# Transformer block pair with several attention forms and gated MLPs

A Trainium2 kernel in raw Bass, and a series of changes to it. Each change is traced through the code, then its result is given.

The kernel keeps a residual of 512 tokens by 1024 features in `X` and streams its weights in 1024-column chunks through the four slots of `RAW`. ACT rounds each dense chunk into `WH`, DVE subtracts to get the remainder `WL`, and PE multiplies high and low parts in three products with `mm3`. Projections and attention scores land in the eight PSUM banks `B[0]` to `B[7]`, and ACT and DVE carry them through the shared tiles `T[0]` to `T[11]`, several of which alternate by `n % 2`. Each engine runs its own program, and only semaphores order them: `Event.mark` adds one when an instruction completes, `wait` holds an engine until a count is reached, and `Chain.done` makes an engine wait for its own last instruction.

## The inputs

The reference program's inputs, by name, type and shape:

~~~text
x: float32 [1, 512, 1024]
c: float32 [1, 1024]
positions: int32 [1, 512]
w_ada: float32 [1, 1024, 3072]
b_ada: float32 [1, 3072]
g_pre: float32 [1, 1024]
g_post: float32 [1, 1024]
w_in: float32 [1, 1024, 3864]
w_out: float32 [1, 1024, 1024]
cmp_pe_k: float32 [1, 32, 64]
cmp_w1_k: float32 [1, 2048, 256]
cmp_w2_k: float32 [1, 256, 64]
cmp_pe_v: float32 [1, 32, 64]
cmp_w1_v: float32 [1, 2048, 256]
cmp_w2_v: float32 [1, 256, 64]
p_2: float32 [1, 1, 512, 256]
g_ffn1_pre_2: float32 [1, 1024]
g_ffn1_post_2: float32 [1, 1024]
w_ffn1_gate_2: float32 [1, 1024, 2816]
w_ffn1_up_2: float32 [1, 1024, 2816]
w_ffn1_down_2: float32 [1, 2816, 1024]
g_mix_pre_2: float32 [1, 1024]
g_mix_post_2: float32 [1, 1024]
w_in_2: float32 [1, 1024, 3072]
g_out_sb_2: float32 [1, 512]
g_out_ch_2: float32 [1, 512]
rel_bias_2: float32 [1, 8, 257]
w_out_2: float32 [1, 1024, 1024]
g_ffn2_pre_2: float32 [1, 1024]
g_ffn2_post_2: float32 [1, 1024]
w_ffn2_gate_2: float32 [1, 1024, 2816]
w_ffn2_up_2: float32 [1, 1024, 2816]
w_ffn2_down_2: float32 [1, 2816, 1024]
w_ple_proj_2: float32 [1, 256, 1024]
w_ple_gate_2: float32 [1, 1024, 1024]
g_ple_post_2: float32 [1, 1024]
~~~

## The kernel

This version passes the check below. Parts that the changes do not touch are left out, as marked.

~~~python
from contextlib import ExitStack
import numpy as np
import concourse.bass as bass
from concourse import mybir
P = 128
SEQ = 512
DM = 1024
KT = DM // P
TT = SEQ // P
HD = 64
NH = 8
FF = 2816
FT = FF // P
PLE = 256
NC = 31
HID = 256
EPS = 1e-6
NEG = -1e30
SCALE = HD ** -0.5
PI = float(np.nextafter(np.float32(np.pi), np.float32(0)))
TWO_PI = 2 * np.pi
ROUND = 1.5 * 2.0 ** 23
TWO_PI_PARTS = (6.28125, 0.0019350051879882812, TWO_PI - 6.28125 - 0.0019350051879882812)
# ... lines 24 to 27 left out
ALU = mybir.AluOpType
ACT = mybir.ActivationFunctionType
AX = mybir.AxisListType
D_P1, D_P2, D_F1, D_D1, D_P5, D_P6, D_F2, D_D2, D_PL = 0, 32, 40, 84, 108, 132, 140, 184, 208
N_DENSE = 218
ADA1, ADA2 = 16, 8
N_CHUNK = N_DENSE + ADA1 + ADA2
ADA_GATE_C = ADA1 + 32
RAW_SLOTS = 4
SPLIT_SLOTS = 2
ROT, TOK, GATE, CMP = "rot", "tok", "gate", "cmp"
P1_KIND = [ROT] * 8 + [TOK] * 4 + [GATE] * 4 + [ROT] * 4 + [CMP] * 2 + [ROT] * 2 + [TOK] * 4 + [GATE] * 4
def stream_index(d):
    return d + ADA1 + (ADA2 if d >= 32 else 0)
def build(nc, a):
    with ExitStack() as ctx:
        base = nc.sbuf_base
        base = (base + 63) // 64 * 64
        KB = 1024
        OFF_X = base
        OFF_U = OFF_X + 16 * KB
        OFF_RAW = OFF_U + 32 * KB
        OFF_WH = OFF_RAW + 16 * KB
        OFF_WL = OFF_WH + 8 * KB
        OFF_H = OFF_WL + 8 * KB
        OFF_T = OFF_H + 96 * KB
        OFF_S = OFF_T + 24 * KB
        def at(name, off, shape, dt=F32):
            return nc.alloc_sbuf_tensor_at(name, shape, dt, offset=off)
        X = at("X", OFF_X, [P, KT, SEQ])
        RG = at("RG", OFF_X, [P, 2, 4, SEQ])
        UH = at("UH", OFF_U, [P, KT, SEQ], F32R)
        UL = at("UL", OFF_U + 16 * KB, [P, KT, SEQ], F32R)
        W1 = at("W1", OFF_U, [P, 2, 16, HID])
        Y_U = at("Y_U", OFF_U, [P, KT, SEQ])
        RAW = at("RAW", OFF_RAW, [P, RAW_SLOTS, 1024])
        WH = at("WH", OFF_WH, [P, SPLIT_SLOTS, 1024], F32R)
        WL = at("WL", OFF_WL, [P, SPLIT_SLOTS, 1024], F32R)
        def hb(name, kb, shape, dt=F32):
            return at(name, OFF_H + kb * KB, shape, dt)
        HH = hb("HH", 0, [P, FT, SEQ], F32R)
        HL = hb("HL", 44, [P, FT, SEQ], F32R)
        QRH, QRL = hb("QRH", 0, [P, 4, SEQ], F32R), hb("QRL", 8, [P, 4, SEQ], F32R)
        KRH, KRL = hb("KRH", 16, [P, 4, SEQ], F32R), hb("KRL", 24, [P, 4, SEQ], F32R)
        VRH, VRL = hb("VRH", 32, [P, 4, SEQ], F32R), hb("VRL", 40, [P, 4, SEQ], F32R)
        DECAY = hb("DECAY", 48, [P, NH, SEQ])
        QNH, QNL = hb("QNH", 64, [P, 4, SEQ], F32R), hb("QNL", 72, [P, 4, SEQ], F32R)
        KNH, KNL = hb("KNH", 80, [P, 2, SEQ], F32R), hb("KNL", 84, [P, 2, SEQ], F32R)
        VNH, VNL = hb("VNH", 88, [P, 4, 256], F32R), hb("VNL", 92, [P, 4, 256], F32R)
        Y_H = hb("Y_H", 0, [P, KT, SEQ])
        ACC = hb("ACC", 0, [P, TT, SEQ])
        SCB = hb("SCB", 8, [P, TT, NH, 32])
        PTC = hb("PTC", 12, [P, TT, 2, P])
# ... lines 81 to 83 left out
        BD = hb("BD", 21, [P, 2, 4, HD])
        KCF = hb("KCF", 23, [P, 4, 32])
        KCH, KCL = hb("KCH", 24, [P, 32], F32R), hb("KCL", 25, [P, 32], F32R)
        QAH, QAL = hb("QAH", 0, [P, 4, SEQ], F32R), hb("QAL", 8, [P, 4, SEQ], F32R)
        KAH, KAL = hb("KAH", 16, [P, 4, SEQ], F32R), hb("KAL", 24, [P, 4, SEQ], F32R)
        VAH, VAL = hb("VAH", 32, [P, 4, SEQ], F32R), hb("VAL", 40, [P, 4, SEQ], F32R)
        QBH, QBL = hb("QBH", 48, [P, 4, SEQ], F32R), hb("QBL", 56, [P, 4, SEQ], F32R)
        KBH, KBL = hb("KBH", 64, [P, 4, SEQ], F32R), hb("KBL", 72, [P, 4, SEQ], F32R)
        VBH, VBL = hb("VBH", 80, [P, 4, SEQ], F32R), hb("VBL", 88, [P, 4, SEQ], F32R)
        MBH, MBL = hb("MBH", 16, [P, 4, SEQ], F32R), hb("MBL", 24, [P, 4, SEQ], F32R)
        MAH = at("MAH", OFF_U, [P, 4, SEQ], F32R)
        MAL = at("MAL", OFF_U + 8 * KB, [P, 4, SEQ], F32R)
        BIAS = at("BIAS", OFF_U + 16 * KB, [P, NH, SEQ])
        SPH = at("SPH", OFF_U, [P, 2048], F32R)
        SPL = at("SPL", OFF_U + 8 * KB, [P, 2048], F32R)
        EP = hb("EP", 0, [P, KT, SEQ])
        YE = hb("YE", 32, [P, KT, SEQ])
        T = [at(f"T{n}", OFF_T + n * 2 * KB, [P, SEQ]) for n in range(12)]
        FC = [at(f"FC{n}", OFF_T + (4 + 2 * n) * 2 * KB, [P, 16, 2, NC]) for n in range(2)]
        AH = [at(f"AH{n}", OFF_T + (8 + n) * 2 * KB, [P, SEQ], F32R) for n in range(2)]
        AL = [at(f"AL{n}", OFF_T + (10 + n) * 2 * KB, [P, SEQ], F32R) for n in range(2)]
        POSI = at("POSI", OFF_T + 11 * 2 * KB, [P, SEQ], I32)
        TM = at("TM", OFF_T + 4 * 2 * KB, [P, 4, P])
        PLT = at("PLT", OFF_T, [P, 2, SEQ])
        PTH = at("PTH", OFF_T + 4 * KB, [P, 2, SEQ], F32R)
        PTL = at("PTL", OFF_T + 8 * KB, [P, 2, SEQ], F32R)
        top = [OFF_S]
        def small(name, shape, dt=F32):
            n = int(np.prod(shape[1:])) * (2 if dt == BF16 else 4)
            t = at(name, top[0], shape, dt)
            top[0] += (n + 31) // 32 * 32
            return t
        CONST = small("CONST", [P, 3, P])
        IDENT, SWAP, ONES = CONST[:, 0, :], CONST[:, 1, :], CONST[:, 2, :]
        TRI = small("TRI", [P, 2, P], F32R)
        IDB = small("IDB", [P, P], BF16)
        MASKB = small("MASKB", [P, 2, P], BF16)
        CMASK = small("CMASK", [P, 2, TT, 32])
        COLS = small("COLS", [P, 4])
        VECS = small("VECS", [P, 80])
        MOD = small("MOD", [P, 24])
        GS = small("GS", [P, 8])
        SC = small("SC", [P, 8])
        GC = small("GC", [P, 8])
        GLS = small("GLS", [P, TT, 24])
        PE2 = small("PE2", [P, 2, 32])
        HIDT = small("HIDT", [P, 2, 2, 62])
        RT = small("RT", [P, TT])
        STAT = small("STAT", [P, 8, NH])
        NMAX = small("NMAX", [P, 4])
        SUMS = small("SUMS", [P, 3, NH])
        assert top[0] <= nc.sbuf_usable_end, (top[0], nc.sbuf_usable_end)
        V_C, V_BADA, V_GPRE, V_GPOST = 0, 8, 32, 40
# ... lines 137 to 139 left out
        B = [nc.alloc_psum_tensor(f"B{n}", [P, SEQ], F32) for n in range(8)]
        def sem(name):
            return ctx.enter_context(nc.semaphore(name))
# ... lines 143 to 149 left out
            def __init__(self, eng, name):
                self.eng, self.sem, self.n = eng, sem(name), 0
            def done(self, ins):
                self.n += 1
                ins.then_inc(self.sem, 1)
                self.eng.wait_ge(self.sem, self.n)
        class Event:
            def __init__(self, name):
                self.sem, self.n = sem(name), 0
            def mark(self, ins):
                self.n += 1
                ins.then_inc(self.sem, 1)
                return ins
        def wait(eng, s, value):
            if value > 0:
                eng.wait_ge(s.sem if isinstance(s, Event) else s, value)
        uses, last = {}, {}
        def use(phase, index, bank, event, value):
            uses[phase, index] = (bank, last.get(bank))
            last[bank] = (event, value)
        def plan_banks():
# ... lines 171 to 193 left out
            for m in range(8):
                use("pg", m, m % 4, E["pl_s"], m + 1)
        def mm3(out, lh, ll, rh, rl, start, stop):
            nc.tensor.matmul(out, lh, rh, start=start, stop=False)
            nc.tensor.matmul(out, lh, rl, start=False, stop=False)
            return nc.tensor.matmul(out, ll, rh, start=False, stop=stop)
        E = {n: Event(n) for n in (
# ... lines 201 to 211 left out
        NSA = {n: Event("nsa_" + n) for n in "s max exp tr hi lo pv".split()}
        BAND = {n: Event("band_" + n) for n in "s max exp tr hi lo pv".split()}
        SBN = {n: Event("sbn_" + n) for n in "sq std y tr hi lo".split()}
        BDN = {n: Event("bdn_" + n) for n in "sq std y tr hi lo".split()}
# ... lines 216 to 218 left out
        ROT_HI = ([(QRH[:, j, :], 1.0) for j in range(4)] + [(KRH[:, j, :], 1.0) for j in range(4)]
                  + [(QNH[:, j, :], SCALE) for j in range(4)] + [(KNH[:, j, :], 1.0) for j in range(2)])
        ROT_LO = ([QRL[:, j, :] for j in range(4)] + [KRL[:, j, :] for j in range(4)]
# ... lines 222 to 226 left out
        def sb_slot(h, kj):
            return 1536 if kj == 0 else (h % 2) * 768 + {3: 0, 2: P, 1: 3 * P}[kj]
        def nsa_unit(i, kind, h):
            g, j, L = h // 4, h % 4, (i + 1) * P
            rows, cols = slice(64 * g, 64 * g + 64), slice(i * P, (i + 1) * P)
            o = slice(kind * P + g * HD, kind * P + (g + 1) * HD)
            return {"L": L, "e": 2 * i + kind, "q": (QNH[rows, j, cols], QNL[rows, j, cols]),
                    "k": (KNH[rows, kind, 0:L], KNL[rows, kind, 0:L]), "mask": MASKB[:, 0, :], "bias": None,
                    "v": lambda b: (VNH[:, b, o], VNL[:, b, o])}
        def band_unit(i, h):
            L = (i + 1) * P
            rows, cols = slice(64 * (h % 2), 64 * (h % 2) + 64), slice(i * P, (i + 1) * P)
            o = slice(h * HD, (h + 1) * HD)
            return {"L": L, "e": i, "q": (QBH[rows, h // 2, cols], QBL[rows, h // 2, cols]),
                    "k": (KBH[rows, h // 2, 0:L], KBL[rows, h // 2, 0:L]), "mask": MASKB[:, 1, :],
                    "bias": BIAS[:, h, SEQ - L:SEQ], "v": lambda b: (VBH[:, b, o], VBL[:, b, o])}
        plan_banks()
        NSA_UNITS = [nsa_unit(i, kind, h) for i in range(TT) for kind in range(2) for h in range(NH)]
        BAND_UNITS = [band_unit(i, h) for i in range(TT) for h in range(NH)]
        block = ctx.enter_context(nc.Block())
        @block.sync
        def _(sp):
            def load(c, slot):
                sp.dma_start(RAW[:, slot, :], a["stream"][c]).then_inc(raw_here[slot], 16)
            for k in range(2):
                sp.dma_start(X[:, 4 * k:4 * k + 4, :],
# ... lines 253 to 264 left out
            for k in range(KT):
                wait(sp, x_new, 32 + k + 1)
                sp.dma_start(a["out"][k * P:(k + 1) * P], X[:, k, :]).then_inc(out_done, 16)
            sp.wait_ge(out_done, 16 * KT)
        @block.gpsimd
        def _(pool):
            def fetch(dst, src, s):
                pool.dma_start(dst, src).then_inc(s, 16)
# ... lines 273 to 291 left out
            def add_to_residual(b):
                for k in range(KT):
                    wait(pool, E["u_t"], 8 * b + k + 1)
                    x_new.mark(nc.gpsimd.tensor_tensor(X[:, k, :], X[:, k, :], T[10 + k % 2][:, :], ALU.add))
# ... lines 296 to 304 left out
            def drop_later(tile, done):
                done.mark(nc.gpsimd.affine_select(out=tile[:, 0:P], in_=tile[:, 0:P], pattern=[[1, P]],
                                                  compare_op=ALU.is_gt, fill=0.0, base=0, channel_multiplier=-1))
            for n in range(32 + 2):
                if n < 32:
                    wait(pool, E["sb_sp"], n + 1)
                    drop_later(T[2 + n % 2], E["sb_spm"])
                if n >= 2:
# ... lines 313 to 321 left out
        def _(act):
            chain = Chain(act, "act_chain")
            def f(out, in_, func, **kw):
                return nc.scalar.activation(out, in_, func, **kw)
            def hi_of_weights(d):
                act.wait_ge(raw_here[d % 4], 16 * (stream_index(d) // 4 + 1))
                if d >= 2:
                    act.wait_ge(mm, d - 1)
                f(WH[:, d % 2, :], RAW[:, d % 4, :], ACT.Copy).then_inc(w_hi, 1)
            def squares(src, s, k, first=8):
                wait(act, E["x_stats"], 8 * s + k - 1)
                return E["x_sq"].mark(f(T[first + k % 2][:, :], src, ACT.Square))
            def rms(s, bank, tile):
                wait(act, E["x_stats"], 8 * s + 8)
                E["x_rms"].mark(f(tile[:, :], bank[:, :], ACT.Sqrt, scale=1.0 / DM, bias=EPS))
            act.wait_ge(const_here, 16 * 7)
            E["silu_c"].mark(f(SC[:, :], VECS[:, V_C:V_C + 8], ACT.Silu))
            act.wait_ge(x_here, 32)
# ... lines 340 to 374 left out
            for u in range(32):
                L = SEQ - P * (u % 4)
# ... lines 377 to 393 left out
            def softmax_units(units, tag, evacuated, finish):
                N = len(units)
                for n in range(N + 6):
                    if n < N:
                        L, e, h = units[n]["L"], units[n]["e"], n % NH
                        wait(act, tag["max"], n + 1)
                        wait(act, tag["tr"], n - 1)
                        if h == 0:
                            wait(act, evacuated, e - 2)
                        tag["exp"].mark(f(T[n % 2][:, 0:L], B[4 + n % 2][:, 0:L], ACT.Exp,
                                          bias=NMAX[:, n % 4:n % 4 + 1], accum_out=SUMS[:, e % 3, h:h + 1]))
                    if 1 <= n <= N:
                        L = units[n - 1]["L"]
                        wait(act, tag["tr"], n)
                        wait(act, tag["pv"], n - 2)
                        tag["hi"].mark(f(AH[(n - 1) % 2][:, 0:L], B[6 + (n - 1) % 2][:, 0:L], ACT.Copy))
                    finish(n)
            def nsa_finish(n):
                if n >= 19 and (n - 19) % 16 == 0:
                    i = (n - 19) // 16
                    wait(act, at_m, i + 1)
                    at_hi.mark(f(UH[:, 4:8, i * P:(i + 1) * P], TM[:, :, :], ACT.Copy))
            softmax_units(NSA_UNITS, NSA, nsa_ev, nsa_finish)
            hi_of_weights(32)
            hi_of_weights(33)
            def project_out(phase, d0, s, Y):
                for m in range(8):
                    hi_of_weights(d0 + m + 2)
                    act.wait_ge(mm, d0 + m + 1)
                    bank = B[uses[phase, m][0]]
                    f(Y[:, m, :], bank[:, :], ACT.Copy)
                    squares(bank[:, :], s, m)
                rms(s, B[4], T[7])
            def prepare(b, s, scale):
# ... lines 428 to 435 left out
            def mlp_up(d0, n0):
                c4 = (d0 + 24) // 4
                with act.Fori(0, 11) as i:
                    for j in range(4):
                        nxt = (j + 2) % 4
                        act.wait_ge(raw_here[nxt], i * 16 + 16 * (c4 + 1 + (j >= 2)))
                        act.wait_ge(mm, i * 4 + (d0 + j + 1))
                        f(WH[:, j % 2, :], RAW[:, nxt, :], ACT.Copy).then_inc(w_hi, 1)
                        if j % 2 == 0:
                            act.wait_ge(f_g, i * 2 + (n0 + j // 2 + 1))
# ... lines 446 to 465 left out
            for c in range(24):
                d = D_P5 + c
                hi_of_weights(d + 2)
                if P5_KIND[c] == TOK:
                    if c % 4 == 3:
                        act.wait_ge(mm, d + 1)
                        wait(act, E["rt"], 1)
                        VH = VAH if c < 12 else VBH
# ... lines 474 to 479 left out
            for n in range(32 + 3):
# ... lines 481 to 487 left out
                if n < 32:
                    L = P * (n % 4 + 1)
# ... lines 490 to 492 left out
                if 2 <= n < 34:
                    u = n - 2
                    L = P * (u % 4 + 1)
# ... lines 496 to 498 left out
                if n >= 3:
                    u = n - 3
                    L = P * (u % 4 + 1)
# ... lines 502 to 504 left out
            def head_norm(tag, src, i, MH):
                f(T[5][:, :], src, ACT.Square, accum_out=STAT[:, 0, i:i + 1]).then_inc(tag["sq"].sem, 1)
                act.wait_ge(tag["sq"].sem, i + 1)
                tag["std"].mark(f(STAT[:, 1, i:i + 1], STAT[:, 0, i:i + 1], ACT.Sqrt, scale=1.0 / SEQ, bias=EPS))
                wait(act, tag["tr"], i + 1)
                tag["hi"].mark(f(MH[:, :, i * P:(i + 1) * P], tag["bank"](i)[:, :].rearrange("p (k q) -> p k q", k=4), ACT.Copy))
# ... lines 511 to 513 left out
            def band_finish(n):
                if n >= 12 and (n - 12) % 8 == 0 and n <= 36:
                    i = (n - 12) // 8
                    wait(act, band_ev, i + 1)
                    head_norm(BDN, T[2 + i % 2][:, :], i, MBH)
# ... lines 519 to 544 left out
        def _(dve):
# ... lines 546 to 548 left out
            def lo_of_weights(d):
                dve.wait_ge(w_hi, d + 1)
                tt(WL[:, d % 2, :], RAW[:, d % 4, :], WH[:, d % 2, :], ALU.subtract).then_inc(w_lo, 1)
            def rstd(s, tile):
                wait(dve, E["x_rms"], s + 1)
                E["x_rstd"].mark(v.reciprocal(tile[:, :], tile[:, :]))
                wait(dve, E["x_rstd"], s + 1)
            dve.wait_ge(const_here, 16 * 7)
            v.tensor_copy(IDB[:, :], IDENT)
            v.tensor_copy(TRI[:, :, :], T[0][:, 0:2 * P].rearrange("p (a n) -> p a n", a=2))
# ... lines 559 to 561 left out
            for n in range(2):
# ... lines 563 to 566 left out
                for part in TWO_PI_PARTS:
                    chain.done(stt(r, q, -part, r, ALU.mult, ALU.add))
                E["angle"].mark(ts(r, r, PI, -PI, ALU.min, ALU.max))
            for n in range(2):
                wait(dve, E["sines"], 2 * n + 2)
                ts(T[2 * n + 1][:, :], T[2 * n + 1][:, :], COLS[:, 2:3], None, ALU.mult)
                chain.done(tt(T[2 * n][:, :], T[2 * n][:, :], T[2 * n][:, :], ALU.mult))
                chain.done(ts(T[2 * n][:, :], T[2 * n][:, :], -2.0, 1.0, ALU.mult, ALU.add))
            rstd(0, T[6])
            dve.wait_ge(ada_used, ADA1)
            chain.done(tt(MOD[:, 0:16], B[4][:, 0:16], VECS[:, V_BADA:V_BADA + 16], ALU.add))
            chain.done(stt(GS[:, :], MOD[:, 8:16], 1.0, VECS[:, V_GPRE:V_GPRE + 8], ALU.add, ALU.mult))
            for k in range(KT + 1):
                if k < KT:
                    wait(dve, E["u_lo"], k - 1)
                    E["u_t"].mark(stt(T[10 + k % 2][:, :], X[:, k, :], GS[:, k:k + 1], T[6][:, :], ALU.mult, ALU.mult))
                if k >= 1:
                    wait(dve, E["u_hi"], k)
                    E["u_lo"].mark(stt(UL[:, k - 1, :], T[10 + (k - 1) % 2][:, :], MOD[:, k - 1:k], UH[:, k - 1, :],
                                       ALU.add, ALU.subtract))
            lo_of_weights(0)
            lo_of_weights(1)
            for d in range(32):
# ... lines 590 to 592 left out
                if kind == CMP:
# ... lines 594 to 596 left out
                    for g in range(2):
                        rows = slice(64 * g, 64 * g + 64)
                        tok = bank[rows, :].rearrange("p (n r) -> p r n", r=16)
                        for l2 in range(2):
                            for part in range(2):
                                pe = PE2[rows, kv, 16 * part + l2:16 * part + 16:2]
                                ins = tt(FC[kv][64 * l2:64 * l2 + 64, 8 * part:8 * part + 8, g, :],
                                         tok[:, l2:16:2, part:part + NC],
                                         pe.unsqueeze(2).broadcast_to([64, 8, NC]), ALU.add)
                                E["k_flat"].mark(ins)
                elif kind == TOK and d % 4 == 3:
                    for t in range(TT):
                        wait(dve, E["v_hi"], (4 if d > 16 else 0) + t + 1)
# ... lines 610 to 613 left out
                if d and P1_KIND[d - 1] == ROT:
                    r = P1_ROT[d - 1]
                    C, S = (T[0], T[1]) if r < 8 else (T[2], T[3])
                    wait(dve, E["q_swap"], r + 1)
                    wait(dve, E["q_lo"], r)
                    tt(T[10][:, :], T[8 + r % 2][:, :], C[:, :], ALU.mult)
                    chain.done(tt(T[11][:, :], B[3][:, :], S[:, :], ALU.mult))
                    E["q_rot"].mark(tt(T[10][:, :], T[10][:, :], T[11][:, :], ALU.add))
                    wait(dve, E["q_hi"], r + 1)
                    E["q_lo"].mark(stt(ROT_LO[r], T[10][:, :], ROT_HI[r][1], ROT_HI[r][0], ALU.mult, ALU.subtract))
            dve.wait_ge(decay_here, 16)
            for n in range(33):
                if n < 32:
                    h, L = n // 4, SEQ - P * (n % 4)
                    wait(dve, E["ret_s"], n + 1)
                    wait(dve, E["ret_lo"], n - 1)
                    E["ret_p"].mark(tt(T[n % 2][:, 0:L], B[4 + n % 3][:, 0:L], DECAY[:, h, 0:L], ALU.mult))
                if n >= 1:
                    u = n - 1
                    L = SEQ - P * (u % 4)
                    wait(dve, E["ret_hi"], u + 1)
                    E["ret_lo"].mark(tt(AL[u % 2][:, 0:L], T[u % 2][:, 0:L], AH[u % 2][:, 0:L], ALU.subtract))
            wait(dve, E["cmp_silu"], 1)
            v.memset(KCF[:, :, :], 0.0)
            v.memset(BD[:, :, :, :], 0.0)
            chain.done(v.memset(HV4[:, :, :, :, :], 0.0))
            for hf in range(2):
                src = HIDT[:, 1, hf, :].rearrange("p (g n) -> p g n", g=2).unsqueeze(2).broadcast_to([P, 2, 4, NC])
                E["cmp_dup"].mark(v.tensor_copy(HV4[:, hf, :, :, 0:NC], src))
            dve.wait_ge(ada_used, ADA1 + ADA2)
            chain.done(tt(MOD[:, 16:24], B[5][:, 0:8], VECS[:, V_BADA + 16:V_BADA + 24], ALU.add))
            E["gate_cols"].mark(tt(GC[:, :], MOD[:, 16:24], VECS[:, V_GPOST:V_GPOST + 8], ALU.mult))
# ... lines 646 to 658 left out
            for i in range(TT):
                x3 = T[i % 2][:, :].rearrange("p (h e) -> p h e", h=NH)
                o3 = B[i][:, :].rearrange("p (h e) -> p h e", h=NH)
                cols = slice(i * P, (i + 1) * P)
                chain.done(v.tensor_reduce(STAT[:, 0, :], o3, AX.X, ALU.add))
                chain.done(ts(STAT[:, 1, :], STAT[:, 0, :], -1.0 / HD, None, ALU.mult))
                wait(dve, E["gn_tr"], i - 1)
                E["gn_x"].mark(tt(x3, o3, STAT[:, 1, :].unsqueeze(2).broadcast_to([P, NH, HD]), ALU.add))
                wait(dve, E["gn_sq"], i + 1)
                E["gn_var"].mark(v.tensor_reduce(STAT[:, 2, :], T[2 + i % 2][:, :].rearrange("p (h e) -> p h e", h=NH), AX.X, ALU.add))
                wait(dve, E["gn_std"], i + 1)
                chain.done(v.reciprocal(STAT[:, 4, :], STAT[:, 3, :]))
                E["gn_y"].mark(tt(x3, x3, STAT[:, 4, :].unsqueeze(2).broadcast_to([P, NH, HD]), ALU.mult))
                wait(dve, E["gn_tr"], i + 1)
                wait(dve, E["gn_lo"], i)
                E["gn_m"].mark(tt(TM[:, :, :], B[7][:, :].rearrange("p (k q) -> p k q", k=4), RG[:, 0, :, cols], ALU.mult))
                wait(dve, E["gn_hi"], i + 1)
                E["gn_lo"].mark(tt(UL[:, 0:4, cols], TM[:, :, :], UH[:, 0:4, cols], ALU.subtract))
            wait(dve, E["cmp_s"], 1)
            def over_heads(which, heads):
                return CMASK[:, which, :, :].unsqueeze(2).broadcast_to([P, TT, heads, 32])
            for g in range(2):
                ins = tt(SCB[:, :, 4 * g:4 * g + 4, :], B[4 + g][:, :].rearrange("p (i h k) -> p i h k", i=TT, h=4),
                         over_heads(0, 4), ALU.add)
            chain.done(ins)
            mx, sm = STAT[:, 0:4, :], STAT[:, 4:8, :]
            chain.done(v.tensor_reduce(mx, SCB[:, :, :, :], AX.X, ALU.max))
            E["cmp_sub"].mark(tt(SCB[:, :, :, :], SCB[:, :, :, :], mx.unsqueeze(3).broadcast_to([P, TT, NH, 32]), ALU.subtract))
            wait(dve, E["cmp_exp"], 1)
            chain.done(v.tensor_reduce(sm, SCB[:, :, :, :], AX.X, ALU.add))
            E["cmp_p"].mark(tt(SCB[:, :, :, :], SCB[:, :, :, :], over_heads(1, NH), ALU.mult))
            chain.done(v.reciprocal(sm, sm))
            chain.done(tt(sm, sm, GLS[:, :, 0:24:3], ALU.mult))
            for i in range(TT):
                wait(dve, E["cmp_o"], i + 1)
                E["cmp_acc"].mark(tt(ACC[:, i, :].rearrange("p (h e) -> p h e", h=NH),
                                     B[(7, 3)[i % 2]][:, :].rearrange("p (h e) -> p h e", h=NH),
                                     sm[:, i, :].unsqueeze(2).broadcast_to([P, NH, HD]), ALU.mult))
            wait(dve, E["cmp_acc"], TT)
            def softmax_units(units, tag, evacuate, finish):
                N = len(units)
                for n in range(N + 6):
                    if n < N:
                        L = units[n]["L"]
                        wait(dve, tag["s"], n + 1)
                        tag["max"].mark(v.tensor_reduce(NMAX[:, n % 4:n % 4 + 1], B[4 + n % 2][:, 0:L], AX.X, ALU.max, negate=True))
                    if 1 <= n <= N:
                        L = units[n - 1]["L"]
                        wait(dve, tag["hi"], n)
                        tag["lo"].mark(tt(AL[(n - 1) % 2][:, 0:L], B[6 + (n - 1) % 2][:, 0:L], AH[(n - 1) % 2][:, 0:L], ALU.subtract))
                    if n >= 9 and n % NH == 1 and (n - 9) // NH < N // NH:
                        e = (n - 9) // NH
                        wait(dve, tag["pv"], NH * (e + 1))
                        chain.done(v.reciprocal(STAT[:, 2, :], SUMS[:, e % 3, :]))
                        evacuate(e)
                    finish(n)
            def by_head(tile, w):
                return tile.rearrange("p (h e) -> p h e", h=NH), w.unsqueeze(2).broadcast_to([P, NH, HD])
# ... lines 717 to 725 left out
            def nsa_finish(n):
                if n >= 19 and (n - 19) % 16 == 0:
                    i = (n - 19) // 16
                    cols = slice(i * P, (i + 1) * P)
                    wait(dve, at_tr, i + 1)
                    at_m.mark(tt(TM[:, :, :], B[3][:, :].rearrange("p (k q) -> p k q", k=4), RG[:, 1, :, cols], ALU.mult))
                    wait(dve, at_hi, i + 1)
                    at_lo.mark(tt(UL[:, 4:8, cols], TM[:, :, :], UH[:, 4:8, cols], ALU.subtract))
# ... lines 734 to 751 left out
            def mlp_up(d0, n0):
                with dve.Fori(0, 11) as i:
                    for j in range(4):
                        nxt = (j + 2) % 4
                        dve.wait_ge(w_hi, i * 4 + (d0 + j + 3))
                        tt(WL[:, j % 2, :], RAW[:, nxt, :], WH[:, j % 2, :], ALU.subtract).then_inc(w_lo, 1)
                        at_n = n0 + j // 2 + 1
                        if j % 2 == 0:
# ... lines 760 to 768 left out
            for m in range(8):
                lo_of_weights(D_P2 + m + 2)
            wait(dve, E["gate_cols"], 1)
            prepare(1, Y_H, GC, 1, 2, VECS[:, V_F1PRE:V_F1PRE + 8])
            mlp_up(D_F1, 0)
# ... lines 774 to 778 left out
            for c in range(24):
# ... lines 780 to 785 left out
                if P5_KIND[c] == TOK:
                    if c % 4 == 3:
                        VH, VL = (VAH, VAL) if c < 12 else (VBH, VBL)
# ... lines 789 to 791 left out
                                                 ALU.mult, ALU.subtract))
                else:
                    dve.wait_ge(mm, d + 1)
                    wait(dve, E["p5_lo"], n - 1)
                    q = stt(T[n % 2][:, :], B[uses["p5", n][0]][:, :], P5_SCALE[n], T[6][:, :], ALU.mult, ALU.mult)
                    E["p5_q"].mark(q)
                    wait(dve, E["p5_hi"], n + 1)
                    E["p5_lo"].mark(tt(P5_LO[n], T[n % 2][:, :], P5_HI[n], ALU.subtract))
                    n += 1
            for n in range(32 + 3):
                if n < 32:
                    L = P * (n % 4 + 1)
                    wait(dve, E["sb_z"], n + 1)
                    wait(dve, E["sb_sp"], n - 1)
                    E["sb_m"].mark(ts(T[n % 2][:, 0:L], B[4 + n % 4][:, 0:L], 40.0, None, ALU.min))
                if 1 <= n <= 32:
                    u = n - 1
                    h, kj = u // 4, 3 - u % 4
                    L, o = SEQ - P * kj, sb_slot(h, kj)
                    wait(dve, E["sb_sph"], u + 1)
                    E["sb_spl"].mark(tt(SPL[:, o:o + L], T[2 + u % 2][:, 0:L], SPH[:, o:o + L], ALU.subtract))
                if n < 32:
                    L = P * (n % 4 + 1)
                    wait(dve, E["sb_l"], n + 1)
                    wait(dve, E["sb_spl"], n - 1)
                    E["sb_sp"].mark(tt(T[2 + n % 2][:, 0:L], B[4 + n % 4][:, 0:L], T[n % 2][:, 0:L], ALU.max))
                if n >= 3:
                    u = n - 3
                    L = P * (u % 4 + 1)
                    wait(dve, E["sb_hi"], u + 1)
                    E["sb_lo"].mark(tt(AL[u % 2][:, 0:L], T[4 + u % 2][:, 0:L], AH[u % 2][:, 0:L], ALU.subtract))
            def head_norm(tag, src, gain, i, ML):
# ... lines 824 to 830 left out
                MH = tag["mh"]
# ... lines 832 to 835 left out
            def band_evacuate(e):
                o, w = by_head(B[e % 2][:, :], STAT[:, 2, :])
                band_ev.mark(tt(T[2 + e % 2][:, :].rearrange("p (h e) -> p h e", h=NH), o, w, ALU.mult))
                wait(dve, band_ev, e + 1)
            def band_finish(n):
                if n >= 12 and (n - 12) % 8 == 0 and n <= 36:
                    i = (n - 12) // 8
                    head_norm(BDN, T[2 + i % 2][:, :], T[6], i, MBL)
# ... lines 844 to 863 left out
        def _(pe):
            mat = nc.tensor.matmul
            def stats(s, k, bank, first=8):
                wait(pe, E["x_sq"], 8 * s + k + 1)
                E["x_stats"].mark(mat(bank[:, :], ONES, T[first + k % 2][:, :], start=(k == 0), stop=(k == KT - 1)))
            def wtile(W, d, n, width=P):
                return W[:, d % 2, n * width:(n + 1) * width]
            def bank_of(phase, n):
                bank, freed = uses[phase, n]
                if freed is not None:
                    wait(pe, *freed)
                return B[bank]
            def modulation(c0, c1, bank):
                for c in range(c0, c1):
                    at_c = c if c < ADA1 else c + 32
                    pe.wait_ge(raw_here[at_c % 4], 16 * (at_c // 4 + 1))
                    for k in range(KT):
                        ins = mat(bank[:, c - c0:c - c0 + 1], RAW[:, at_c % 4, k * P:(k + 1) * P], SC[:, k:k + 1],
                                  start=(k == 0), stop=(k == KT - 1))
                    ins.then_inc(ada_used, 1)
            def feature_chunk(d, out, uh, ul, each=None):
                pe.wait_ge(w_lo, d + 1)
                for k in range(KT):
                    if each is not None:
                        each(k)
                    ins = mm3(out[:, :], wtile(WH, d, k), wtile(WL, d, k), uh(k), ul(k), k == 0, k == KT - 1)
                    if each is not None and k:
                        each(k, True)
                ins.then_inc(mm, 1)
                if each is not None:
                    each(KT, True)
            def token_chunk(d, q, N):
                pe.wait_ge(w_lo, d + 1)
                for kk in range(2):
                    k = 2 * q + kk
                    for t in range(TT):
                        cols = slice(t * P, (t + 1) * P)
                        ins = mm3(B[4 + t][:, 0:N], UH[:, k, cols], UL[:, k, cols], wtile(WH, d, kk, N), wtile(WL, d, kk, N),
                                  k == 0, k == KT - 1)
                ins.then_inc(mm, 1)
            u_in = (lambda k: UH[:, k, :]), (lambda k: UL[:, k, :])
            pe.wait_ge(const_here, 16 * 7)
            for k in range(KT):
                stats(0, k, B[5], first=4)
            wait(pe, E["silu_c"], 1)
            modulation(0, ADA1, B[4])
            for d in range(32):
                kind = P1_KIND[d]
                if kind == TOK:
# ... lines 913 to 915 left out
                else:
                    out = bank_of("p1", d)
                    feature_chunk(d, out, *u_in, each=(lambda k, after=False: None if after else wait(pe, E["u_lo"], k + 1)) if d == 0 else None)
                if d and P1_KIND[d - 1] == ROT:
                    r = P1_ROT[d - 1]
                    wait(pe, E["q_copy"], r + 1)
# ... lines 922 to 926 left out
            wait(pe, E["v_lo"], 8)
            wait(pe, E["q_lo"], 14)
            for n in range(32 + 2):
                if n < 32:
                    h, kj = n // 4, n % 4
                    rows, cols = slice(64 * (h % 2), 64 * (h % 2) + 64), slice(kj * P, (kj + 1) * P)
                    L = SEQ - P * kj
# ... lines 934 to 936 left out
                if n >= 2:
                    u = n - 2
                    h, kj = u // 4, u % 4
                    wait(pe, E["ret_lo"], u + 1)
                    for i in range(kj, TT):
                        q = slice((i - kj) * P, (i - kj + 1) * P)
                        o = slice(h * HD, (h + 1) * HD)
                        ins = mm3(B[i][:, o], AH[u % 2][:, q], AL[u % 2][:, q], VRH[:, kj, o], VRL[:, kj, o],
                                  kj == 0, kj == i)
                    E["ret_pv"].mark(ins)
            pe.wait_ge(w1_here, 32)
            wait(pe, E["k_flat"], 16)
            for kv in range(2):
                for hf in range(2):
                    for lp in range(16):
                        ins = mat(B[7][:, (2 * kv + hf) * 64:(2 * kv + hf) * 64 + 62], W1[:, kv, lp, hf * P:(hf + 1) * P],
                                  FC[kv][:, lp, :, :], start=(lp == 0), stop=(lp == 15))
            E["cmp_h"].mark(ins)
            wait(pe, E["ret_p"], 32)
            modulation(ADA1, ADA1 + ADA2, B[5])
            pe.wait_ge(w2_here, 32)
            wait(pe, E["cmp_silu"], 1)
            for swapped in range(2):
                for hf in range(2):
                    mat(B[6][:, 64 * swapped:64 * swapped + 62], W2K[:, hf, swapped, :], HIDT[:, 0, hf, :],
                        start=(hf == 0), stop=(hf == 1))
            wait(pe, E["cmp_dup"], 2)
            for g in range(2):
                for hf in range(2):
                    ins = mat(B[6][:, P + HD * g:P + HD * (g + 1)], HV4[:, hf, g, :, :], W2V[:, hf, :],
                              start=(hf == 0), stop=(hf == 1))
            E["cmp_kv"].mark(ins)
            def transposes(bank, tile):
                for k in range(4):
                    ins = nc.tensor.transpose(bank[:, k * P:(k + 1) * P], tile[:, k * P:(k + 1) * P], IDENT)
                return ins
            for i in range(TT):
                wait(pe, E["gn_y"], i + 1)
                wait(pe, E["gn_lo"], i)
                E["gn_tr"].mark(transposes(B[7], T[i % 2]))
            wait(pe, E["gate_cols"], 1)
            wait(pe, E["cmp_kl"], 1)
            for i in range(TT):
                for h in range(NH):
                    g, j = h // 4, h % 4
                    rows, cols = slice(64 * g, 64 * g + 64), slice(i * P, (i + 1) * P)
                    o = i * P + 32 * j
                    ins = mm3(B[4 + g][:, o:o + 32], QNH[rows, j, cols], QNL[rows, j, cols], KCH[rows, :], KCL[rows, :],
                              True, True)
            E["cmp_s"].mark(ins)
            wait(pe, E["cmp_p"], 1)
            wait(pe, E["cmp_bd"], 8)
            wait(pe, E["gn_lo"], TT)
            for i in range(TT):
                wait(pe, E["cmp_tc"], i - 1)
                for g in range(2):
                    ins = nc.tensor.transpose(B[6][:, (i % 2) * 256 + g * P:(i % 2) * 256 + (g + 1) * P],
                                              SCB[:, i, 4 * g:4 * g + 4, :], IDENT)
                E["cmp_t"].mark(ins)
                wait(pe, E["cmp_tc"], i + 1)
# ... lines 997 to 1001 left out
            def softmax_units(units, tag, evacuated, ring, finish):
                N = len(units)
                for n in range(N + 6):
                    if n < N:
                        x = units[n]
                        L = x["L"]
                        S = B[4 + n % 2]
                        wait(pe, tag["exp"], n - 1)
                        mm3(S[:, 0:L], *x["q"], *x["k"], True, False)
                        if x["bias"] is not None:
                            mat(S[:, 0:L], IDENT, x["bias"], start=False, stop=False)
                        tag["s"].mark(mat(S[:, L - P:L], IDB[:, :], x["mask"], start=False, stop=True))
                    if 1 <= n <= N:
                        m = n - 1
                        L = units[m]["L"]
                        wait(pe, tag["exp"], m + 1)
                        wait(pe, tag["lo"], m - 1)
                        for b in range(L // P):
                            ins = nc.tensor.transpose(B[6 + m % 2][:, b * P:(b + 1) * P], T[m % 2][:, b * P:(b + 1) * P], IDENT)
                        tag["tr"].mark(ins)
                    if 2 <= n <= N + 1:
                        m = n - 2
                        x = units[m]
                        e, h = x["e"], m % NH
                        wait(pe, tag["lo"], m + 1)
                        if h == 0:
                            wait(pe, evacuated, e - ring + 1)
                        nb = x["L"] // P
                        for b in range(nb):
                            cols = slice(b * P, (b + 1) * P)
                            vh, vl = x["v"](b)
                            ins = mm3(B[e % ring][:, h * HD:(h + 1) * HD], AH[m % 2][:, cols], AL[m % 2][:, cols], vh, vl,
                                      b == 0, b == nb - 1)
                        tag["pv"].mark(ins)
                    finish(n)
            def nsa_finish(n):
                if n >= 18 and (n - 18) % 16 == 0:
                    i = (n - 18) // 16
                    wait(pe, nsa_acc, 2 * i + 2)
                    wait(pe, at_lo, i)
                    at_tr.mark(transposes(B[3], ACC[:, i, :]))
            softmax_units(NSA_UNITS, NSA, nsa_ev, 3, nsa_finish)
            def project_out(phase, d0, s, uh, ul):
                for m in range(8):
                    out = bank_of(phase, m)
                    feature_chunk(d0 + m, out, uh, ul)
                    if m:
                        stats(s, m - 1, B[4])
                stats(s, 7, B[4])
            def first_of(b, s):
                def each(k, after=False):
                    if not after:
                        wait(pe, E["u_lo"], 8 * b + k + 1)
                    else:
                        stats(s, k - 1, B[4])
                return each
# ... lines 1058 to 1104 left out
            wait(pe, E["p5_vlo"], 8)
            wait(pe, E["p5_lo"], 16)
            for n in range(32 + 4):
                if n < 32:
                    h, kj = n // 4, 3 - n % 4
                    rows, cols = slice(64 * (h % 2), 64 * (h % 2) + 64), slice(kj * P, (kj + 1) * P)
                    L = SEQ - P * kj
# ... lines 1112 to 1114 left out
                if 1 <= n <= 32:
                    u = n - 1
                    h, kj = u // 4, 3 - u % 4
                    L = SEQ - P * kj
                    wait(pe, E["sb_spl"], u + 1)
                    for tile in range(kj, 4):
                        o = sb_slot(h, tile)
# ... lines 1122 to 1136 left out
            def head_transposes(tag, i):
                wait(pe, tag["y"], i + 1)
                wait(pe, tag["lo"], tag["before"](i))
                tag["tr"].mark(transposes(tag["bank"](i), T[4]))
            for i in range(TT):
                head_transposes(SBN, i)
            def band_finish(n):
                if n >= 12 and (n - 12) % 8 == 0 and n <= 36:
                    head_transposes(BDN, (n - 12) // 8)
# ... lines 1146 to 1160 left out
            for m in range(8):
                out = bank_of("pg", m)
                feature_chunk(D_PL + 2 + m, out, *u_in,
                              each=(lambda k, after=False: None if after else wait(pe, E["u_lo"], 32 + k + 1)) if m == 0 else None)
                if m:
                    stats(8, m - 1, B[4])
# ... lines 1167 to 1190 left out
def feature_tiles(w):
    K, M = w.shape
    return w.reshape(K // P, P, M // P, P).transpose(2, 1, 0, 3).reshape(M // P, P, K)
def token_tiles(w):
    N = w.shape[1]
    t = w.reshape(4, 2, P, N).transpose(0, 2, 1, 3).reshape(4, P, 2 * N)
    return np.concatenate([t, np.zeros((4, P, 1024 - 2 * N), w.dtype)], 2)
def down_tiles(w):
    t = feature_tiles(w)
    t = np.concatenate([t, np.zeros((8, P, 3 * 1024 - FF), w.dtype)], 2)
    return t.reshape(8, P, 3, 1024).transpose(0, 2, 1, 3).reshape(24, P, 1024)
def vector_tiles(v):
    return v.reshape(-1, P).T
def layout(inp):
# ... lines 1205 to 1233 left out
    pe2 = np.stack([np.tile(inp[n][0].T, (2, 1)) for n in ("cmp_pe_k", "cmp_pe_v")], 1)
# ... lines 1235 to 1249 left out
def kernel(**inputs):
# ... lines 1251 to 1256 left out
    a = {k: nc.dram_tensor("in_" + k, v.shape, mybir.dt.from_np(v.dtype), kind="ExternalInput").ap()
         for k, v in arrays.items()}
    a["out"] = nc.dram_tensor("out", (DM, SEQ), F32, kind="ExternalOutput").ap()
# ... lines 1260 to 1263 left out
~~~

## The check

Each version is built for the chip and then run in the instruction-level simulator with its race detector on. The run must end, and the outputs must be finite and agree with the reference within bounds. A version can fail by a data race (a PSUM bank conflict among them), a semaphore race, a deadlock, NaN or inf, wrong values, a read of memory that it has not written, or a refusal by the build. The simulator fills memory that was never written with NaN and refuses most reads of bytes that still belong to an earlier tile.

## Change 1, to the kernel above

~~~diff
--- before.py
+++ after.py
@@ -409,8 +409,8 @@
                         tag["hi"].mark(f(AH[(n - 1) % 2][:, 0:L], B[6 + (n - 1) % 2][:, 0:L], ACT.Copy))
                     finish(n)
             def nsa_finish(n):
-                if n >= 19 and (n - 19) % 16 == 0:
-                    i = (n - 19) // 16
+                if n >= 20 and (n - 20) % 16 == 0:
+                    i = (n - 20) // 16
                     wait(act, at_m, i + 1)
                     at_hi.mark(f(UH[:, 4:8, i * P:(i + 1) * P], TM[:, :, :], ACT.Copy))
             softmax_units(NSA_UNITS, NSA, nsa_ev, nsa_finish)
@@ -675,18 +675,18 @@
                 wait(dve, E["gn_hi"], i + 1)
                 E["gn_lo"].mark(tt(UL[:, 0:4, cols], TM[:, :, :], UH[:, 0:4, cols], ALU.subtract))
             wait(dve, E["cmp_s"], 1)
-            def over_heads(which, heads):
-                return CMASK[:, which, :, :].unsqueeze(2).broadcast_to([P, TT, heads, 32])
-            for g in range(2):
-                ins = tt(SCB[:, :, 4 * g:4 * g + 4, :], B[4 + g][:, :].rearrange("p (i h k) -> p i h k", i=TT, h=4),
-                         over_heads(0, 4), ALU.add)
+            def over_heads(which, i0, n):
+                return CMASK[:, which, i0:i0 + n, :].unsqueeze(2).broadcast_to([P, n, NH, 32])
+            for n in range(2):
+                ins = tt(SCB[:, 2 * n:2 * n + 2, :, :], B[4 + n][:, :].rearrange("p (i h k) -> p i h k", i=2, h=NH),
+                         over_heads(0, 2 * n, 2), ALU.add)
             chain.done(ins)
             mx, sm = STAT[:, 0:4, :], STAT[:, 4:8, :]
             chain.done(v.tensor_reduce(mx, SCB[:, :, :, :], AX.X, ALU.max))
             E["cmp_sub"].mark(tt(SCB[:, :, :, :], SCB[:, :, :, :], mx.unsqueeze(3).broadcast_to([P, TT, NH, 32]), ALU.subtract))
             wait(dve, E["cmp_exp"], 1)
             chain.done(v.tensor_reduce(sm, SCB[:, :, :, :], AX.X, ALU.add))
-            E["cmp_p"].mark(tt(SCB[:, :, :, :], SCB[:, :, :, :], over_heads(1, NH), ALU.mult))
+            E["cmp_p"].mark(tt(SCB[:, :, :, :], SCB[:, :, :, :], over_heads(1, 0, TT), ALU.mult))
             chain.done(v.reciprocal(sm, sm))
             chain.done(tt(sm, sm, GLS[:, :, 0:24:3], ALU.mult))
             for i in range(TT):
@@ -980,8 +980,8 @@
                 for h in range(NH):
                     g, j = h // 4, h % 4
                     rows, cols = slice(64 * g, 64 * g + 64), slice(i * P, (i + 1) * P)
-                    o = i * P + 32 * j
-                    ins = mm3(B[4 + g][:, o:o + 32], QNH[rows, j, cols], QNL[rows, j, cols], KCH[rows, :], KCL[rows, :],
+                    o = (i % 2) * 256 + 32 * h
+                    ins = mm3(B[4 + i // 2][:, o:o + 32], QNH[rows, j, cols], QNL[rows, j, cols], KCH[rows, :], KCL[rows, :],
                               True, True)
             E["cmp_s"].mark(ins)
             wait(pe, E["cmp_p"], 1)
~~~

The compressed-attention scores move from one PSUM bank per head group to one per pair of token tiles, with the mask addition regrouped to match, and ACT's `at_hi` copy runs one `n` later. Two things are to be checked: whether `B[4 + i // 2]` holds each score where the write to `SCB` reads it, and whether ACT reaches `at_hi` without needing anything DVE issues after its `at_hi` wait.

For token tile `i` and head `h`, PE writes 32 columns at `(i % 2) * 256 + 32 * h` of `B[4 + i // 2]`, and DVE reads that bank as `"p (i h k) -> p i h k"` with `i=2, h=NH`, so the addresses agree. The stationary operand is `QNH[rows, j, cols]`, with `rows` starting at partition `64 * g`. At `i = 0`, head 3 uses partitions 0-63 and writes columns 96-127 of `B[4]`; head 4 uses 64-127 and writes columns 128-159 of `B[4]`, over the same 128 output partitions. No wait stands inside the two loops. The Trainium skill's PSUM page forbids different row tiles in one bank quadrant at the same time, so the pair collides.

At n = 19 DVE marks `at_m` and stops at `wait(dve, at_hi, i + 1)`. ACT now copies in `finish(20)`, behind `wait(act, tag["max"], n + 1)`, which needs 21. DVE marks that maximum at its own n = 20, so the circle closes in a deadlock. It is met second: DVE gets there only after `cmp_s`.

Verdict: it fails with a data race.

Result: the version failed with a data race.

~~~text
PsumBankConflict: PSUM bank conflict (core 0): PE WRITE(B4) and the earlier PE WRITE(B4) both use PSUM bank 4, partitions 0-31, and nothing orders them: the earlier instruction is PE instruction #1418 and engine PE is only synchronized with PE instructions through #1402. PSUM collision: two Tensor Engine matmuls from different row tiles (stationary operands at SBUF partitions 0 and 64, tiling mode 64x128) write the same PSUM bank quadrant (partitions 0-127 and 0-127) without ordering. The PE array runs different row tiles of one tiling mode concurrently; on trn2 this is NRT error 1004 (PSUM_COLLISION) at 4 or more fp32 columns per matmul and silently wrong sums at 1-2 columns. Order the two with a semaphore wait, or put them on different banks. (neuron-cc's scheduler fences such pairs, in a pass concourse does not run; Tile serializes the accesses to each PSUM bank.)
[cut]
~~~

## Change 2, to the kernel above

~~~diff
--- before.py
+++ after.py
@@ -578,7 +578,6 @@
             chain.done(stt(GS[:, :], MOD[:, 8:16], 1.0, VECS[:, V_GPRE:V_GPRE + 8], ALU.add, ALU.mult))
             for k in range(KT + 1):
                 if k < KT:
-                    wait(dve, E["u_lo"], k - 1)
                     E["u_t"].mark(stt(T[10 + k % 2][:, :], X[:, k, :], GS[:, k:k + 1], T[6][:, :], ALU.mult, ALU.mult))
                 if k >= 1:
                     wait(dve, E["u_hi"], k)
~~~

The change removes DVE's wait on `u_lo` ahead of the multiply that writes `T[10 + k % 2]` in the first modulation loop. Two things are to be checked: whether DVE's `u_lo` subtraction two steps back has read that tile before it is overwritten, and whether ACT's read of the same tile for `u_hi` is ordered before the overwrite by the waits that remain.

At step k DVE issues the multiply into `T[10 + k % 2]`, then `wait(dve, E["u_hi"], k)`, then the subtraction for k - 1, which reads `T[10 + (k - 1) % 2]`. Around k = 2 the order is: multiply 1 into `T[11]`, wait for `u_hi` at 1, subtraction 0 reading `T[10]`, multiply 2 writing `T[10]`. The last two are neighbours on DVE's queue. The one wait left in the loop stands before the subtraction, so its count says nothing about the subtraction's end. The write to `T[10]` has no semaphore order behind that read, and k = 3 to 7 repeat the pattern.

ACT's read for `u_hi` of k - 2 is counted at k - 1, and DVE passed that count before the subtraction of k - 2. That place holds.

On a chip the Vector engine takes its instructions from a strict FIFO, so the subtraction is issued ahead of the overwrite. The race detector still requires a wait that has seen the read complete.

Verdict: it fails with a data race.

Result: the version failed with a data race.

~~~text
RaceCondition: Single-core race (core 0)
WRITE(T10_115) without proper synchronization with prior op READ(T10_115) which is DVE instruction #30, but this WRITE is only synchronized with DVE instructions through #28.
Prior Instruction I-2829 : DVE TensorScalarPtr wait:S[u_hi]>=1 out=[dt.float32r@UL_52_set:[[4096, 128], [1, 512]]] in=[dt.float32@T10_115_set:[[512, 128], [1, 512]], dt.float32@MOD_135_set:[[24, 128], [1, 1]], dt.float32r@UH_51_set:[[4096, 128], [1, 512]]] op0=AluOpType.add reverse0=False op1=AluOpType.subtract reverse1=False apply_transpose=False is_tensor_scalar_addr=False is_scalar_tensor_tensor=True is_tensor_tensor_scan=False negate_second_output=False  update:S[u_lo]++1
[cut]
~~~

## Change 3, to the kernel above

~~~diff
--- before.py
+++ after.py
@@ -792,7 +792,6 @@
                                                  ALU.mult, ALU.subtract))
                 else:
                     dve.wait_ge(mm, d + 1)
-                    wait(dve, E["p5_lo"], n - 1)
                     q = stt(T[n % 2][:, :], B[uses["p5", n][0]][:, :], P5_SCALE[n], T[6][:, :], ALU.mult, ALU.mult)
                     E["p5_q"].mark(q)
                     wait(dve, E["p5_hi"], n + 1)
@@ -802,7 +801,6 @@
                 if n < 32:
                     L = P * (n % 4 + 1)
                     wait(dve, E["sb_z"], n + 1)
-                    wait(dve, E["sb_sp"], n - 1)
                     E["sb_m"].mark(ts(T[n % 2][:, 0:L], B[4 + n % 4][:, 0:L], 40.0, None, ALU.min))
                 if 1 <= n <= 32:
                     u = n - 1
~~~

The change removes two DVE waits ahead of writes to `T[n % 2]`: on `p5_lo` in the projection loop and on `sb_sp` before `sb_m`. Two things are to be checked: whether `p5_hi` and `p5_lo` of `n - 2` have read the tile before the new product lands, and whether every use of it up to `sb_sp` of `n - 2` is over before `sb_m` overwrites it.

Product n writes `T[n % 2]`, last read for n - 2 by ACT's `p5_hi` and DVE's `p5_lo`. DVE passed `wait(dve, E["p5_hi"], n + 1)`, there n - 1, before issuing that `p5_lo`, so ACT's read is over. DVE then issued product n - 1 and waited for `p5_hi` at n. That count includes ACT's rounding of product n - 1, which needs the product complete. VectorE is a strict FIFO, by the Trainium skill's PSUM page, so `p5_lo` of n - 2, issued earlier, has finished reading.

`sb_m` of n writes `T[n % 2]`, last read by `sb_sp` of n - 2. `wait(dve, E["sb_l"], n + 1)` put ACT's work on the tile ahead of that maximum. In step n - 1 DVE waits for `sb_sph` at n - 1 before `sb_spl`. `SPH` is the copy of the tile that `sb_sp` of n - 2 wrote, so that maximum is complete before step n begins. For indices 0 and 1 both removed waits asked for 0 or less and did nothing.

Verdict: it passes the check.

Result: the version passed the check.

## Change 4, to the kernel above

~~~diff
--- before.py
+++ after.py
@@ -670,7 +670,6 @@
                 chain.done(v.reciprocal(STAT[:, 4, :], STAT[:, 3, :]))
                 E["gn_y"].mark(tt(x3, x3, STAT[:, 4, :].unsqueeze(2).broadcast_to([P, NH, HD]), ALU.mult))
                 wait(dve, E["gn_tr"], i + 1)
-                wait(dve, E["gn_lo"], i)
                 E["gn_m"].mark(tt(TM[:, :, :], B[7][:, :].rearrange("p (k q) -> p k q", k=4), RG[:, 0, :, cols], ALU.mult))
                 wait(dve, E["gn_hi"], i + 1)
                 E["gn_lo"].mark(tt(UL[:, 0:4, cols], TM[:, :, :], UH[:, 0:4, cols], ALU.subtract))
~~~

The change removes DVE's wait on `gn_lo` before the product marked `gn_m` writes `TM` in the group-norm loop. Two things are to be checked: whether the previous tile's `gn_lo` subtraction has read `TM` before the new product overwrites it, and whether ACT's `gn_hi` read of `TM` for that tile is ordered before the overwrite by the waits that remain.

`gn_m` of tile `i` writes `TM`, which DVE's `gn_lo` of tile i - 1 reads. The line above the removed one is `wait(dve, E["gn_tr"], i + 1)`. PE marks `gn_tr` once per tile on its transposes, and ahead of tile `i`'s transposes stands `wait(pe, E["gn_lo"], i)`. With 4 tiles, `gn_tr` at 2 therefore needs `gn_lo` at 1, at 3 needs 2, and at 4 needs 3. When DVE passes its `gn_tr` wait, PE has seen `i` subtractions complete, the last of them tile i - 1's, so the read of `TM` is over. At i = 0 the removed wait asked for 0 and did nothing.

ACT reads `TM` for `gn_hi` to fill `UH[:, 0:4, cols]`. DVE waits for `gn_hi` at i + 1 before the subtraction of the same tile, which for tile i - 1 is a count of `i`, one loop step earlier. Product `i` comes later in DVE's program than that wait. The removed wait counted DVE's own subtractions and added nothing about ACT, so ACT's read stays ordered.

Verdict: it passes the check.

Result: the version passed the check.

## Change 5, to the kernel above

~~~diff
--- before.py
+++ after.py
@@ -873,14 +873,6 @@
                 if freed is not None:
                     wait(pe, *freed)
                 return B[bank]
-            def modulation(c0, c1, bank):
-                for c in range(c0, c1):
-                    at_c = c if c < ADA1 else c + 32
-                    pe.wait_ge(raw_here[at_c % 4], 16 * (at_c // 4 + 1))
-                    for k in range(KT):
-                        ins = mat(bank[:, c - c0:c - c0 + 1], RAW[:, at_c % 4, k * P:(k + 1) * P], SC[:, k:k + 1],
-                                  start=(k == 0), stop=(k == KT - 1))
-                    ins.then_inc(ada_used, 1)
             def feature_chunk(d, out, uh, ul, each=None):
                 pe.wait_ge(w_lo, d + 1)
                 for k in range(KT):
@@ -902,11 +894,9 @@
                                   k == 0, k == KT - 1)
                 ins.then_inc(mm, 1)
             u_in = (lambda k: UH[:, k, :]), (lambda k: UL[:, k, :])
-            pe.wait_ge(const_here, 16 * 7)
+            pe.wait_ge(const_here, 16 * 6)
             for k in range(KT):
-                stats(0, k, B[5], first=4)
-            wait(pe, E["silu_c"], 1)
-            modulation(0, ADA1, B[4])
+                stats(0, k, B[5])
             for d in range(32):
                 kind = P1_KIND[d]
                 if kind == TOK:
@@ -953,7 +943,6 @@
                                   FC[kv][:, lp, :, :], start=(lp == 0), stop=(lp == 15))
             E["cmp_h"].mark(ins)
             wait(pe, E["ret_p"], 32)
-            modulation(ADA1, ADA1 + ADA2, B[5])
             pe.wait_ge(w2_here, 32)
             wait(pe, E["cmp_silu"], 1)
             for swapped in range(2):
@@ -974,7 +963,6 @@
                 wait(pe, E["gn_y"], i + 1)
                 wait(pe, E["gn_lo"], i)
                 E["gn_tr"].mark(transposes(B[7], T[i % 2]))
-            wait(pe, E["gate_cols"], 1)
             wait(pe, E["cmp_kl"], 1)
             for i in range(TT):
                 for h in range(NH):
~~~

The change removes `modulation`, its two calls and PE's waits on `silu_c` and `gate_cols`, lowers PE's `const_here` threshold, and makes the first `stats` calls use the default tiles. Two things are to be checked: whether every wait on `ada_used` and read of the modulation sums in `B[4]` and `B[5]` has a producer, and whether `T[8 + k % 2]` holds the squares that `x_sq` announces.

`ins.then_inc(ada_used, 1)` stood inside `modulation` and goes with it. DVE still waits for `ada_used` at `ADA1` = 16, and later at 24, before it reads `B[4][:, 0:16]` and `B[5][:, 0:8]`. With that producer gone DVE stops at the first of these waits for good. `stats` now reads `T[8 + k % 2]`, while the passing kernel took these squares from `T[4 + k % 2]` and the diff leaves ACT alone, so the tiles no longer match; that place does not decide.

What decides stands ahead of both. ACT and DVE wait for `const_here` at `16 * 7`, seven transfers of 16 each. PE now waits at `16 * 6` = 96. The Trainium skill's DMA page says that a transfer's 16 increments come from engines finishing independently and that nothing orders DMAs across those engines. The first six transfers reach 96, and so do the last six. PE then passes this wait without knowing which load is missing. A wait that different sets of transfers can satisfy is a semaphore race. It is PE's first wait, so it is met before the standstill on `ada_used`.

Verdict: it fails with a semaphore race.

Result: the version failed with a semaphore race.

~~~text
SemaphoreRace: PE (I-4825) waits for semaphore $105 const_here >= 96, which can be met by Pool (I-365) (incremented it to 16), Pool (I-366) (incremented it to 32), Pool (I-367) (incremented it to 48), Pool (I-369) (incremented it to 64), Pool (I-370) (incremented it to 80), Pool (I-371) (incremented it to 96) and also by Pool (I-366) (incremented it to 32), Pool (I-367) (incremented it to 48), Pool (I-369) (incremented it to 64), Pool (I-370) (incremented it to 80), Pool (I-371) (incremented it to 96), Pool (I-372) (incremented it to 112): on hardware the wait may pass after either.
~~~
